# A change to a kernel

A Trainium2 kernel in raw Bass. Each change is traced through the code before it is run; then its result is given, and at the end why.

## The inputs

From the reference program:

~~~python
D_MODEL = 1024
BATCH = 1
SEQ = 256
DEPTH = 2
MEM_LEN = 256
N_BRANCHES = 4
MIX_WIDTH = D_MODEL // N_BRANCHES
HEAD_DIM = 64
MIX_HEADS = MIX_WIDTH // HEAD_DIM
NSA_CMP_LEN = 32
NSA_CMP_STRIDE = 16
NSA_SLC_LEN = 64
NSA_TOP_N = 8
NSA_WINDOW = 512
Q_BLOCK = 128
FORCE_BONUS = 1e4
N_BUCKETS = 32
MAX_DISTANCE = 128
RET_CHUNK = 128
ROPE_BASE = 10000.0
RET_NORM_EPS = 1e-5
RWKV_DECAY_LORA = 32
RWKV_AAA_LORA = 32
RWKV_GATE_LORA = 64
RWKV_GN_EPS = 64e-5
RWKV_SIZES = (MIX_WIDTH, MIX_WIDTH, MIX_WIDTH, RWKV_DECAY_LORA, RWKV_AAA_LORA, RWKV_GATE_LORA)
RWKV_COLS = sum(RWKV_SIZES)
CONV_WIDTH = 3
XA_HEADS = 4
XA_HEAD_DIM = D_MODEL // XA_HEADS
D_FF = 4 * D_MODEL
IN_SIZES = (MIX_WIDTH, 6 * HEAD_DIM, 3 * MIX_HEADS, 4 * MIX_WIDTH, RWKV_COLS, 3 * MIX_WIDTH, N_BRANCHES * D_MODEL)
IN_COLS = sum(IN_SIZES)
RMS_EPS = 1e-6
NEG_INF = -1e30
N_EVEN = (DEPTH + 1) // 2
N_ODD = DEPTH // 2
EPS = 1e-6
LRU_WIDTH = D_MODEL // 2
LRU_BLOCKS = 8
CONV_W = 4
LRU_C = 8.0
def setup_inputs(seed=0):
    out = dict(first_inputs(seed))
    for name, value in second_inputs(seed + 1).items():
        if name != "x":
            out[name + "_2"] = value
    return out
def setup_inputs(seed=0):
    import zlib
    import numpy as np
    out = dict(_drawn_inputs(seed))
    spreads = {}
    factors = {'nsa_cmp_pe': 5.785,
     'ret_norm_g': 5.321,
     'rwkv_w2': 3.366,
     'rwkv_a0': 2.883,
     'rwkv_k_k': 5.744,
     'rwkv_k_a': 4.569,
     'rwkv_ln_g': 5.78,
     'rwkv_ln_b': 6.197,
     'ln_xa_pre': 2.961,
     'ln_xa_post': 2.781,
     'ln_mlp_pre': 3.108,
     'ln_mlp_post': 3.304,
     'norm_mix_2': 6.098,
     'norm_ffn_2': 5.494,
     'norm_final_2': 8.184,
     'ev_conv_b_2': 6.596,
     'ev_ga_w_2': 3.684,
     'ev_ga_b_2': 27.174,
     'ev_gx_b_2': 8.0,
     'ev_f_b_2': 62.812,
     'od_gate_b_2': 8.0,
     'od_head_norm_2': 25.347}
    for name, (base, spread) in spreads.items():
        noise = np.random.default_rng([zlib.crc32(name.encode()), seed]).standard_normal(out[name].shape)
        drawn = base * np.exp(spread * noise) if base else spread * noise
        out[name] = jnp.asarray(drawn.astype(out[name].dtype))
    for name, factor in factors.items():
        out[name] = (out[name] * factor).astype(out[name].dtype)
    return out
~~~

## The kernel

This version passes the check below. Parts that the changes do not touch are left out, as marked.

~~~python
import math
from contextlib import ExitStack
import numpy as np
import concourse.bass as bass
from concourse import mybir
F32 = mybir.dt.float32
U32 = mybir.dt.uint32
I32 = mybir.dt.int32
ALU = mybir.AluOpType
ACT = mybir.ActivationFunctionType
AX = mybir.AxisListType.X
P = 128
# ... lines 13 to 23 left out
UNIT = 1024
# ... lines 25 to 31 left out
NEXP = 8
BIG, SMALL = 128, 64
PAIRS = NEXP // 2
STEP = 256
UPS = FFE // STEP
LEVELS = [2, 4, 8, 16, 32, 64]
SIDE = (0, 1, 3, 2)
C_IDENT, C_EPS, C_RMASK, C_LEVEL, C_M1T, C_PAIR, C_SEL, C_IOTA, C_TMASK, C_CAUSAL, C_COS, C_SIN, C_ONES, C_ZEROS, C_BEFORE, C_W = np.cumsum(
    [0, 128, 1, 128, 128 * len(LEVELS), 128, 128, NEXP * 128, BIG, 1, P + T, NT * 32, NT * 32, 128, 128, 128]).tolist()
def bucket(d):
    half = NBUCKET // 2
# ... lines 43 to 177 left out
        self.sem = ctx.enter_context(nc.semaphore(name))
# ... lines 179 to 185 left out
def build(nc, a, out):
# ... lines 187 to 193 left out
    def sem(name):
        return count_of(name).sem
    def value(s, count):
        return count if loop.reg is None else loop.reg * s.per_round + count
    def up(name, by=1):
        s = count_of(name)
        s.posted += by
        if loop.reg is not None:
            loop.touched[(s, "")] = s.per_round
        return by
    def at(name):
        return value(count_of(name), count_of(name).posted)
    def due(who, name, by=1):
        s = count_of(name)
        s.taken[who] = s.taken.get(who, 0) + by
        if loop.reg is not None:
            loop.touched[(s, who)] = s.per_round
        return value(s, s.taken[who])
# ... lines 212 to 229 left out
    with ctx:
        x = sb("x", [P, NT, D])
        hT = sb("hT", [P, KD, T])
        fbT = sb("fbT", [P, 8 * UNIT])
# ... lines 234 to 240 left out
        slabB = sb("slabB", [P, 2, 2048])
        work = sb("work", [P, 16 * UNIT])
        cst = sb("cst", [P, C_W])
        resets = sb("resets", [P, HC, CH])
        ps = ctx.enter_context(nc.psum_tensor("ps", [P, 8, 512], F32))
        stat = sb("stat", [P, 64])
        st2 = sb("st2", [P, 64])
        def U(n, units=1, off=0, size=None, parts=P):
            size = units * UNIT if size is None else size
            return work[0:parts, n * UNIT + off:n * UNIT + off + size]
        def banks(b, n=1, parts=P):
            return ps[0:parts, b:b + n, :].rearrange("p b c -> p (b c)")
        ident = cst[:, C_IDENT:C_IDENT + 128]
        pair_ones = cst[:, C_PAIR:C_PAIR + P]
        zeros = cst[:, C_ZEROS:C_ZEROS + 128]
        sel = cst[0:NEXP, C_SEL:C_SEL + NEXP * 128].rearrange("p (e m) -> p e m", e=NEXP)
        causal = [cst[:, C_CAUSAL + n * P:C_CAUSAL + n * P + (n + 1) * P] for n in range(NT)]
# ... lines 258 to 266 left out
        lng, lnb, w2s, a2s, g2s = (param(n, "p (l c) -> p l c", l=DEPTH) for n in ("lng", "lnb", "w2s", "a2s", "g2s"))
        convw = param("convw", "p (l j k) -> p l j k", l=DEPTH, j=3)
        convw2 = param("convw2", "p (j k) -> p j k", j=4)
        vec2 = {n: prm[:, PARAM_AT[n]:PARAM_AT[n] + 4] for n in VEC2}
# ... lines 271 to 287 stand in the diff
            return U(g % 2, off=256, size=P)
        def hidden_a_sums(g):
            return U(g % 2, off=384, size=4 * SMALL).rearrange("p (q c) -> p q c", q=4)
        def silu_a(g):
# ... lines 292 to 303 left out
        down_a_sums = merged.rearrange("p k t -> p (k t)").rearrange("p (i z n) -> p i z n", i=4, z=2)
        def slot_sums(p):
            return hT[:, 4 * (p % 2):4 * (p % 2) + 4, :].rearrange("p i (k c) -> p i k c", k=4)
        def extras(g):
# ... lines 308 to 313 stand in the diff
            return U(5, off=512 * (p % 2), size=NT * (BIG + SMALL)).rearrange("p (t c) -> p t c", t=NT)
        def slots_a(p):
            return U(8 + 4 * (p % 2)).rearrange("p (k c) -> p k c", k=KD)
        def slots_b(p):
            return U(13, off=512 * (p % 2), size=512).rearrange("p (k c) -> p k c", k=KD)
        pick_gate = U(7, size=768).rearrange("p (s t c) -> p s t c", s=3, t=NT)
        spread = U(9, size=768).rearrange("p (s t) -> p s t", s=3)
        y_a, y_b = U(10).rearrange("p (s b n) -> p s b n", s=2, b=2), U(11, size=512)
        y_1, y_2, y_3 = U(11, off=512, size=256), U(11, off=768, size=256), U(9, off=768, size=256)
        def halves_of(n, half=0):
# ... lines 324 to 340 left out
        rw_out = banks(6, 2).rearrange("p (r w n x) -> p r w n x", r=2, w=2, n=NT)
# ... lines 342 to 399 left out
        def fox_scores_of(g):
            n = 512 * (g // 2 + 1)
            return banks(0, 2)[:, 512 * g * (g < 2):512 * g * (g < 2) + n].rearrange("p (h s) -> p h s", h=4)
# ... lines 403 to 405 left out
        class Ring:
            def __init__(self, name, bufs, used=None):
                self.name, self.bufs, self.used = name, bufs, used or f"{name}_used"
                self.loaded = self.taken = 0
                self.ends = []
            def load(self, sp, parts, end=None):
                n, b = self.loaded, self.loaded % len(self.bufs)
                self.loaded += 1
                self.ends.append(end or (self.used, 1))
                if n >= len(self.bufs):
                    name, by = self.ends[n - len(self.bufs)]
                    sp.wait_ge(sem(name), due("sp", name, by))
                full = f"{self.name}_full{b}"
                for dst, src in parts:
                    sp.dma_start(dst(self.bufs[b]), src).then_inc(sem(full), up(full, 16))
            def take(self, pe, parts=1):
                b = self.taken % len(self.bufs)
                self.taken += 1
                full = f"{self.name}_full{b}"
                pe.wait_ge(sem(full), due("pe", full, 16 * parts))
# ... lines 426 to 432 stand in the diff
            n = dict(slabs)[c0] - c0
            return (lambda s: s[:, 0:KD * n]), block_of(w, start_of(slabs, c0), KD * n)
# ... lines 435 to 441 stand in the diff
        block = ctx.enter_context(nc.Block())
        @block.sync
        def _(sp):
            def linear(w, n, ends, first=0):
                for c0, end in zip(range(first, n, 512), ends):
                    ringA.load(sp, [cols(w, slabs_of(n), c0)], end)
# ... lines 448 to 451 left out
            def ffn_steps(steps, gated, w13, w2, last=None):
                for n in range(steps + 1):
                    if n < steps and gated:
                        ringA.load(sp, [(whole, w13[n])], ("hidden_psum", 2) if n < plain_steps(gated) else ("up_products", 4))
                    elif n < steps and n % 2 == 0:
                        ringA.load(sp, [(whole, w13[n // 2])], ("hidden_psum", 4) if n < plain_steps(gated) else ("up_products", 4))
                    if n:
                        ringB.load(sp, [(whole, w2[n - 1])], last if n == steps else None)
            for t in range(NT):
                sp.dma_start(x[:, t, :], a["x"][0, t * P:(t + 1) * P, :]).then_inc(sem(f"x_loaded{t}"), up(f"x_loaded{t}", 16))
                if t == 0:
                    sp.dma_start(cst[:, 0:C_RMASK], a["consts"][:, 0:C_RMASK]).then_inc(sem("ident_loaded"), up("ident_loaded", 16))
            sp.dma_start(prm[:, 0:GAIN_W], a["params"][:, 0:GAIN_W]).then_inc(sem("gains_loaded"), up("gains_loaded", 16))
            for l in range(DEPTH):
                w = a["w_in"][l]
                for c0, n in ((0, 4), (KS0, 3)):
                    ringA.load(sp, [cols(w, IN_SLABS, c0)], groups(n))
                ringA.load(sp, [(lambda s: s[:, 0:3 * CMP_STRIDE * HD], a["nsa_cmp_w"][l])], ("cmp_psum", 1))
                for c0, n in ((RET0, 2), (RET0 + 512, 2), (CONV0, 2), (CONV0 + 512, 1), (RWKV0, 4), (RWKV0 + 512, 3)):
                    ringA.load(sp, [cols(w, IN_SLABS, c0)], groups(n))
# ... lines 472 to 522 left out
        def _(pool):
# ... lines 524 to 538 left out
            with nc.allow_non_contiguous_dma(reason="rows for every partition"):
                pool.wait_ge(sem("slabA_full0"), 16)
                pool.dma_start(cst[:, C_RMASK:C_W], a["consts"][:, C_RMASK:C_W]).then_inc(sem("consts_loaded"), up("consts_loaded", 16))
# ... lines 542 to 545 left out
                pool.dma_start(fbT[:, 0:2048], a["bias"]).then_inc(sem("bias_table"), up("bias_table", 16))
                pool.dma_start(fbT[:, 2048:4096], a["decay"]).then_inc(sem("decay_loaded"), up("decay_loaded", 16))
                first = True
                for l in range(DEPTH):
                    for n in posts:
# ... lines 551 to 555 left out
                        pool.dma_start(gainrow[:, :], row(a[n][l], P)).then_inc(sem("gainrow_loaded"), up("gainrow_loaded", 16))
                pool.wait_ge(sem("nsa_done"), due("pool", "nsa_done", DEPTH))
                pool.dma_start(fbT[:, 0:1024], a["lru_gate_w"]).then_inc(sem("lru_gate_loaded"), up("lru_gate_loaded", 16))
                for src in (a["od_head_norm_2"][0], a["norm_final_2"]):
                    pool.wait_ge(sem("gainrow_used"), due("pool", "gainrow_used"))
                    pool.dma_start(gainrow[:, :], row(src, P)).then_inc(sem("gainrow_loaded"), up("gainrow_loaded", 16))
        @block.tensor
        def _(pe):
# ... lines 564 to 592 left out
            def seven(w, tokens, ws, ts_, turned=False):
# ... lines 594 to 599 left out
                for part in (factors[0:4], factors[4:7]):
                    g = next_bank()
                    for c, (lhs, rhs) in enumerate(part):
                        if c == 2 and len(part) == 4:
                            pe.wait_ge(sem("sums_ready"), due("pe", "sums_ready"))
# ... lines 605 to 1011 left out
            def ffn(steps, gated, edges):
# ... lines 1013 to 1023 left out
                def up_products(i, w, s, part):
# ... lines 1025 to 1030 left out
                    bank = up_bank(i, w, part, steps)
                    if bank > 1:
                        pe.wait_ge(sem("sums_ready"), due("pe", "sums_ready"))
                    elif (i, w, part) != (begun, 0, 0):
                        pe.wait_ge(sem("products_out"), due("pe", "products_out"))
                    for c, (lhs, rhs) in enumerate(factors[4 * part:4 * part + 4]):
                        if c == 2 and part == 0:
                            pe.wait_ge(sem("sums_ready"), due("pe", "sums_ready"))
# ... lines 1039 to 1041 left out
                def down_products(i, w2, c0, c1):
                    he, hs, ws = hidden_of_step(i), hidden_sums(i), down_sums(i)
                    if c0 == 0:
                        pe.wait_ge(sem("sums_ready"), due("pe", "sums_ready", 2))
# ... lines 1046 to 1052 left out
                def rows_of(i, w2, t):
                    he = U(i % 2, size=512).rearrange("p (j t) -> p j t", j=2)
# ... lines 1055 to 1079 left out
                for i in range(begun, steps - 1):
                    s = up_slab(i)
                    up_products(i, 0, s, 0)
                    w2 = down_slab()
# ... lines 1084 to 1102 left out
                if not gated:
                    pe.wait_ge(sem("sums_ready"), due("pe", "sums_ready"))
# ... lines 1105 to 1110 left out
                if not gated:
                    pe.wait_ge(sem("sums_ready"), due("pe", "sums_ready"))
                rows_of(i - 1, w2_[0], 1).then_inc(sem("slabB_used"), up("slabB_used"))
                rows_of(i, w2_[1], 1).then_inc(sem(edges), up(edges))
            def dense_pair():
                for n in range(2 * UPS + 1):
# ... lines 1117 to 1124 left out
                    if n:
                        w2 = down_rings[(n - 1) % 2].take(pe).rearrange("p (j n) -> p j n", j=2)
                        he = U((n - 1) % 2, size=512).rearrange("p (j t) -> p j t", j=2)
# ... lines 1128 to 1230 left out
            out_rows(0, 1, range(KD // 2, KD)).then_inc(sem("sum_psum"), up("sum_psum"))
# ... lines 1232 to 1238 left out
            out_rows(1, 1, range(KD // 2, KD)).then_inc(sem("sum_psum"), up("sum_psum"))
# ... lines 1240 to 1315 left out
            def up_a(g, part):
# ... lines 1317 to 1324 left out
                for c, (lhs, rhs) in enumerate(factors[4 * part:4 * part + 4]):
                    if c == 2 and part == 0:
                        pe.wait_ge(sem("sums_ready"), due("pe", "sums_ready"))
                    for k in range(4):
                        for z in range(2):
                            last = mm(ps[SMALL * z:SMALL * (z + 1), 0, c * P:(c + 1) * P], lhs[:, k, :], rhs[:, k, z * P:(z + 1) * P], start=(k == 0), stop=(k == 3))
                done = "up_a" if part else "up_products"
                last.then_inc(sem(done), up(done))
            def up_b(g):
                s, xs = up_rings[1].take(pe), slots_b(g // UPS)
                v = s.rearrange("p (w k n) -> p k w n", w=2, k=KD)
                for k in range(KD):
                    for j in range(2):
                        last = mm(ps[SMALL * j:SMALL * (j + 1), 1, 0:2 * P].rearrange("p (w n) -> p w n", w=2), xs[:, k, :], v[:, k, :, j * P:(j + 1) * P],
                                  start=(k == 0), stop=(k == KD - 1))
                last.then_inc(sem("up_b"), up("up_b"))
            def down_a(g):
                w2 = down_rings[0].take(pe).rearrange("p (j z b n) -> p j b z n", j=2, z=2, b=2)
                he, hs, ws = hidden_a(g), hidden_a_sums(g), down_a_sums
                pe.wait_ge(sem("sums_ready"), due("pe", "sums_ready", 2))
                if g and g % UPS == 0:
                    pe.wait_ge(sem("pair_summed"), due("pe", "pair_summed", 2))
                for c, (lhs, rhs) in enumerate(((he[:, 0, 0, :], w2[:, 0, 0]), (he[:, 0, 1, :], w2[:, 1, 0]), (hs[:, 3, :], w2[:, 1, 1]), (he[:, 1, 1, :], ws[:, 3]),
                                                (hs[:, 0, :], ws[:, 0]), (hs[:, 1, :], ws[:, 1]), (hs[:, 2, :], ws[:, 2]))):
                    for z in range(2):
# ... lines 1350 to 1355 stand in the diff
                pe.wait_ge(sem("hidden_a"), due("pe", "hidden_a"))
                for half in range(2):
                    tr(ps[:, 7, half * P:(half + 1) * P], rows_a(g)[:, half, :], P)
                pe.wait_ge(sem("rows_b"), due("pe", "rows_b"))
                tr(ps[:, 7, 2 * P:3 * P], rows_b(g), P).then_inc(sem("turned_b"), up("turned_b"))
            def down_b(g):
                w2 = down_rings[1].take(pe).rearrange("p (j n) -> p j n", j=2)
                if (g + 1) % UPS not in extras(g + 1):
                    pe.wait_ge(sem("hidden_b"), due("pe", "hidden_b"))
                he = hidden_b(g).rearrange("p (j c) -> p j c", j=2)
                for j in range(2):
                    for half in range(2):
                        last = mm(ps[SMALL * half:SMALL * (half + 1), 6, :], he[:, j, :], w2[:, j, half * 512:(half + 1) * 512],
                                  start=(g % UPS == 0 and j == 0), stop=(g % UPS == UPS - 1 and j == 1))
                last.then_inc(sem("down_b"), up("down_b"))
            def gather(p, first, bank):
                for i in range(2):
                    k = first + i
                    for t in range(NT):
                        last = mm(slots_psum(bank, 1)[:, 0, i, :], hrows[:, t, k * P:(k + 1) * P], pick(p)[:, t, :], start=(t == 0), stop=(t == NT - 1))
# ... lines 1376 to 1382 left out
            def extra(g):
                p, i = divmod(g, UPS)
# ... lines 1385 to 1390 left out
                if p < PAIRS - 1:
                    if i == 8:
                        pe.wait_ge(sem("picked"), due("pe", "picked", 2 * NT))
                    if i >= 8 and i in extras(g):
                        gather(p + 1, 2 * (i - 8), 7)
# ... lines 1396 to 1426 stand in the diff
            with pe.If(fullest <= 8 * BIG):
                pe.wait_ge(sem("picked"), due("pe", "picked", 2 * NT))
                for j in range(4):
                    gather(0, 2 * j, 4 + j)
                for g in range(PAIRS * UPS):
                    p, i = divmod(g, UPS)
# ... lines 1433 to 1443 left out
                    up_a(g, 1)
                    if g:
                        down_a(g - 1)
# ... lines 1447 to 1453 stand in the diff
                r.taken = n
            with pe.Else():
                seed()
                pe.wait_ge(sem("ranked"), due("pe", "ranked"))
                for t in range(NT):
                    last = tr(ps[0:NEXP, 1, t * P:(t + 1) * P], gates_r[:, t, :], P)
                last.then_inc(sem("router_T_psum"), up("router_T_psum"))
                gatesT = U(4, off=64, size=T, parts=NEXP)
                pe.wait_ge(sem("router_T"), due("pe", "router_T"))
                for e in range(NEXP):
# ... lines 1464 to 1466 left out
                with pe.Fori(0, PAIRS) as p:
                    enter(p)
                    dense_pair()
                    leave(PAIRS)
                close("sum_psum")
        @block.scalar
        def _(act):
# ... lines 1474 to 1476 left out
            def take():
                act.wait_ge(sem("proj_ready"), due("act", "proj_ready"))
                b = proj["act"] % PROJ
                proj["act"] += 1
                return ps[:, b, :]
# ... lines 1482 to 1530 left out
            def after(name, post, order=(0, 1)):
                load_root()
                for t in order:
# ... lines 1534 to 1536 left out
                    act.wait_ge(sem("norm_in"), due("act", "norm_in"))
# ... lines 1538 to 1578 left out
            for l in range(DEPTH):
# ... lines 1580 to 1677 left out
                for t in range(NT):
                    act.wait_ge(sem("cross_out_psum"), due("act", "cross_out_psum"))
                    nc.scalar.activation(xo[:, :, t * P:(t + 1) * P], banks(2 * t, 2).rearrange("p (c t) -> p c t", c=KD), ACT.Copy).then_inc(sem("cross_out"), up("cross_out"))
# ... lines 1681 to 1711 left out
            for w, n in enumerate(("ev_ga_b_2", "ev_gx_b_2")):
                for c in range(4):
                    done = "lru_sigmoids" if w and c == 3 else "act_order"
                    nc.scalar.activation(lru[w][:, c * T:(c + 1) * T], banks(4 + 2 * w, 2)[:, c * T:(c + 1) * T], ACT.Sigmoid, bias=vec2[n][:, c:c + 1]).then_inc(sem(done), up(done))
# ... lines 1716 to 1739 left out
            def fox_turned(g):
                act.wait_ge(sem("fox_turned"), due("act", "fox_turned"))
                n = 512 * (g // 2 + 1)
                nc.scalar.activation(fox_PT(g), banks(6, 2)[:, 512 * (g == 1):512 * (g == 1) + n], ACT.Copy).then_inc(sem("fox_PT"), up("fox_PT"))
# ... lines 1744 to 1834 left out
        def _(dve):
# ... lines 1836 to 1867 left out
            def norm_columns(gain, dst, t):
                for half in range(2):
# ... lines 1870 to 1872 left out
                    if gain is None:
# ... lines 1874 to 1877 left out
            def post_residual(t):
                inv_rms(stat[:, 8 + t:9 + t])
                if t == 0:
                    dve.wait_ge(sem("gainrow_loaded"), due("dve", "gainrow_loaded", 16))
                done = "gainrow_used" if t else "dve_order"
                v.scalar_tensor_tensor(U(13), banks(4 + 2 * t, 2), stat[:, 8 + t:9 + t], gainrow[:, :], ALU.mult, ALU.mult).then_inc(sem(done), up(done))
# ... lines 1884 to 1892 stand in the diff
                    residual(t)
                    norm_rows(x, hrows, t)
                    norm_columns(gain, hT, t)
            def softmax(n, scale, table, factor=None, b=4, after=None):
                S3 = U(0)[:, 0:4 * n].rearrange("p (h s) -> p h s", h=4)
                p = banks(b, 2)[:, 0:4 * n].rearrange("p (h s) -> p h s", h=4)
                dve.wait_ge(sem("scores"), due("dve", "scores"))
                if table is None:
# ... lines 1901 to 1909 left out
                if factor is not None:
# ... lines 1911 to 1914 left out
                if after is not None:
# ... lines 1916 to 1918 left out
                v.tensor_copy(U(1)[0:w, 0:cols_], banks(6, 2, w)[:, 0:cols_]).then_inc(sem("weightsT_ready"), up("weightsT_ready"))
                dve.wait_ge(sem("weightsT_ready"), at("weightsT_ready"))
            def ffn(steps, gated, gate=None):
                for i in range(steps):
                    for j in range(2):
                        b = 2 * (i % 2) + j
                        he, a1 = U(i % 2, off=j * T, size=T), U(2 + b, size=T)
                        dve.wait_ge(sem("hidden_act"), due("dve", "hidden_act"))
                        if not gated:
                            v.tensor_tensor(he, a1, a1, ALU.mult).then_inc(sem("hidden_ready"), up("hidden_ready"))
                            dve.wait_ge(sem("hidden_ready"), at("hidden_ready"))
                        elif gate is None:
                            v.tensor_tensor(he, a1, ps[:, b, T:2 * T], ALU.mult).then_inc(sem("hidden_ready"), up("hidden_ready"))
                            dve.wait_ge(sem("hidden_ready"), at("hidden_ready"))
                        else:
                            v.tensor_tensor(a1, a1, gate(i % 2), ALU.mult).then_inc(sem("gate_order"), up("gate_order"))
                            dve.wait_ge(sem("gate_order"), at("gate_order"))
                            v.tensor_tensor(he, a1, ps[:, b, T:2 * T], ALU.mult).then_inc(sem("hidden_ready"), up("hidden_ready"))
# ... lines 1937 to 1944 left out
            def block_sums(dst, w):
# ... lines 1946 to 1950 left out
                v.tensor_tensor(dst[:, 3], a12, dst[:, 1], ALU.subtract).then_inc(sem("sums_ready"), up("sums_ready"))
                dve.wait_ge(sem("sums_ready"), at("sums_ready"))
# ... lines 1953 to 1965 left out
            def ffn_products(steps, gated):
# ... lines 1967 to 1974 left out
                def down_sums_of(i):
                    w2, ws = loaded(ringB, slab2 + i).rearrange("p (j h n) -> p j h n", j=2, h=2), down_sums(i)
                    sub(ws[:, 0, :], w2[:, 0, 1, :], w2[:, 0, 0, :])
                    sub(ws[:, 1, :], w2[:, 1, 1, :], ws[:, 0, :])
                    sub(ws[:, 2, :], w2[:, 1, 1, :], w2[:, 0, 1, :])
                    v.tensor_tensor(ws[:, 3, :], w2[:, 1, 0, :], ws[:, 1, :], ALU.subtract).then_inc(sem("sums_ready"), up("sums_ready"))
                    dve.wait_ge(sem("sums_ready"), at("sums_ready"))
                def hidden_sums_of(i):
                    he, hs = hidden_of_step(i), hidden_sums(i)
# ... lines 1984 to 1986 left out
                    v.tensor_tensor(hs[:, 3, :], he[:, 2, :], hs[:, 1, :], ALU.subtract).then_inc(sem("sums_ready"), up("sums_ready"))
                    dve.wait_ge(sem("sums_ready"), at("sums_ready"))
                def plain(i):
                    for j in range(2):
                        he, a1 = U(i % 2, off=j * T, size=T), U(2 + 2 * (i % 2) + j, size=T)
                        dve.wait_ge(sem("hidden_act"), due("dve", "hidden_act"))
                        other = ps[:, plain_bank(i, j, gated), T:2 * T] if gated else a1
                        v.tensor_tensor(he, a1, other, ALU.mult).then_inc(sem("hidden_ready"), up("hidden_ready"))
# ... lines 1995 to 2006 left out
                def hidden(i, done="dve_order"):
                    he, a1 = U(i % 2, size=512), U(2 + i % 2, size=512)
                    combine(i, gated, hidden_of_step(i))
                    if gated:
                        dve.wait_ge(sem("hidden_act"), due("dve", "hidden_act"))
                        v.tensor_tensor(he, he, a1, ALU.mult).then_inc(sem(done), up(done))
                    else:
                        v.scalar_tensor_tensor(he, he, 0.0, he, ALU.max, ALU.mult).then_inc(sem(done), up(done))
                    dve.wait_ge(sem(done), at(done))
                sum_1, sum_2, sum_3 = U(12, size=512), U(12, off=512, size=512), U(13, size=512)
                def first_tokens():
# ... lines 2018 to 2022 left out
                    v.tensor_tensor(ps[:, 5, :], ps[:, 5, :], sum_3, ALU.add).then_inc(sem("sums_ready"), up("sums_ready"))
                    dve.wait_ge(sem("sums_ready"), at("sums_ready"))
                def second_tokens():
                    add(sum_3, ps[:, 3, :], sum_2)
                    add(ps[:, 6, :], ps[:, 6, :], sum_3)
                    v.tensor_tensor(ps[:, 7, :], ps[:, 7, :], sum_3, ALU.add).then_inc(sem("sums_ready"), up("sums_ready"))
                    dve.wait_ge(sem("sums_ready"), at("sums_ready"))
# ... lines 2030 to 2075 left out
            for l in range(DEPTH):
# ... lines 2077 to 2354 left out
                for t in range(NT):
                    dve.wait_ge(sem("weightsT_psum"), due("dve", "weightsT_psum"))
                    v.tensor_copy(cross_PT(t), banks(4 + 2 * t, 2)).then_inc(sem("weightsT_ready"), up("weightsT_ready"))
# ... lines 2358 to 2494 left out
            v.tensor_copy(U(14), banks(6, 2)).then_inc(sem("gla_in_sbuf"), up("gla_in_sbuf"))
            dve.wait_ge(sem("gla_in_sbuf"), at("gla_in_sbuf"))
            def gla_out(n):
# ... lines 2498 to 2501 left out
                if n == 0:
                    dve.wait_ge(sem("gainrow_loaded"), due("dve", "gainrow_loaded", 16))
                v.tensor_tensor(gla_o[:, n, :], gla_o[:, n, :], gainrow[:, :], ALU.mult).then_inc(sem("gla_in_sbuf"), up("gla_in_sbuf"))
                dve.wait_ge(sem("gla_in_sbuf"), at("gla_in_sbuf"))
            def gla_columns(n):
                dve.wait_ge(sem("gla_in_psum"), due("dve", "gla_in_psum"))
                v.tensor_copy(merged[:, :, n * P:(n + 1) * P], banks(4 + 2 * n, 2).rearrange("p (k t) -> p k t", k=KD)).then_inc(sem("gla_in_sbuf"), up("gla_in_sbuf"))
# ... lines 2509 to 2538 left out
            v.max_index(expert_u, by_size, key).then_inc(sem("experts_ranked"), up("experts_ranked"))
            dve.wait_ge(sem("experts_ranked"), at("experts_ranked"))
            stt(most, by_size[0:1, PAIRS:PAIRS + 1], float(BIG // SMALL), by_size[0:1, 0:1], ALU.mult, ALU.max)
            v.tensor_copy(most_int, most).then_inc(sem("most_known"), up("most_known"))
# ... lines 2543 to 2556 left out
            def pick_b(p):
                r = PAIRS + p
                for t in range(NT):
                    v.tensor_scalar(pick(p)[:, t, BIG:BIG + SMALL], slots_iota[:, 0:SMALL], slot_r[:, t, r:r + 1], chosen_r[:, t, r:r + 1], ALU.is_equal, ALU.mult).then_inc(sem("picked"), up("picked"))
# ... lines 2561 to 2571 left out
            in_order_of_rank(4, 6).then_inc(sem("ranked"), up("ranked"))
            dve.wait_ge(sem("ranked"), at("ranked"))
            fullest = dve.value_load(most_int, min_val=0, max_val=4096)
            before_branch = counts_now()
            with dve.If(fullest <= 8 * BIG):
# ... lines 2577 to 2588 left out
                def then(ins):
                    ins.then_inc(sem("gate_order"), up("gate_order"))
                    dve.wait_ge(sem("gate_order"), at("gate_order"))
                def take_slots(p, first, bank, n):
                    dve.wait_ge(sem("slots_a_psum"), due("dve", "slots_a_psum", n))
                    src, ks = slots_psum(bank, n), slice(first, first + 2 * n)
                    gains = gain[:, ks, :].rearrange("p (b k) o -> p b k o", k=2)
                    then(v.tensor_tensor(slots_a(p)[:, ks, :].rearrange("p (b k) c -> p b k c", k=2), src[:, :, :, 0:BIG], gains.broadcast_to([P, n, 2, BIG]), ALU.mult))
                    v.tensor_tensor(slots_b(p)[:, ks, :].rearrange("p (b k) c -> p b k c", k=2), src[:, :, :, BIG:BIG + SMALL], gains.broadcast_to([P, n, 2, SMALL]), ALU.mult).then_inc(sem("slots_a"), up("slots_a"))
                    dve.wait_ge(sem("slots_a"), at("slots_a"))
                def take_spread(s0, n):
                    dve.wait_ge(sem("slots_a_psum"), due("dve", "slots_a_psum"))
                    v.tensor_copy(spread[:, s0:s0 + n, :].rearrange("p s t -> p (s t)"), ps[:, 7, 0:n * T]).then_inc(sem("slots_a"), up("slots_a"))
                    dve.wait_ge(sem("slots_a"), at("slots_a"))
                def sums_of_slots(p):
                    xs, d = slots_a(p).rearrange("p (h k) c -> p h k c", h=2), slot_sums(p)
                    b11, b12, b21, b22 = xs[:, 0, :, 0:SMALL], xs[:, 0, :, SMALL:BIG], xs[:, 1, :, 0:SMALL], xs[:, 1, :, SMALL:BIG]
                    then(v.tensor_tensor(d[:, 0], b12, b11, ALU.subtract))
                    then(v.tensor_tensor(d[:, 1], b22, d[:, 0], ALU.subtract))
                    then(v.tensor_tensor(d[:, 2], b22, b12, ALU.subtract))
                    then(v.tensor_tensor(d[:, 3], b21, d[:, 1], ALU.subtract))
                def up_slab_of(g):
                    dve.wait_ge(sem(f"up_a_full{g % 2}"), 16 * (g // 2 + 1))
                    w = up_rings[0].bufs[g % 2].rearrange("p (w h k n) -> p w h k n", w=2, h=2, k=4)
                    return w[:, 0, 0], w[:, 0, 1], w[:, 1, 0], w[:, 1, 1]
                def first_up_sums(g):
                    a11, a12, a21, a22 = up_slab_of(g)
                    then(v.tensor_tensor(up_a_sums(0), a21, a22, ALU.add))
                    then(v.tensor_tensor(up_a_sums(1), up_a_sums(0), a11, ALU.subtract))
                def second_up_sums(g):
                    a11, a12, a21, a22 = up_slab_of(g)
# ... lines 2620 to 2630 stand in the diff
                def turned(g, b_first):
                    dve.wait_ge(sem("turned_b"), due("dve", "turned_b"))
                    if not b_first:
                        then(v.tensor_copy(hidden_a(g).rearrange("p s j c -> p (s j c)"), ps[:, 7, 0:2 * P]))
# ... lines 2635 to 2641 stand in the diff
                    then(v.tensor_tensor(hs[:, 2, :], he[:, 0, 0, :], he[:, 1, 0, :], ALU.subtract))
                    v.tensor_tensor(hs[:, 3, :], he[:, 0, 1, :], hs[:, 1, :], ALU.subtract).then_inc(sem("sums_ready"), up("sums_ready"))
                    dve.wait_ge(sem("sums_ready"), at("sums_ready"))
                def join_up():
                    p, d = products_a, joined_a
                    then(v.tensor_tensor(d[:, 0:4:3, :], p[:, 1:4:2, :], p[:, 0:1, :].broadcast_to([P, 2, P]), ALU.add))
                    then(v.tensor_tensor(both_a, p[:, 2:5:2, :], d[:, 3:4, :].broadcast_to([P, 2, P]), ALU.add))
                    then(v.tensor_tensor(d[:, 1:3, :], both_a, p[:, 5:7, :], ALU.add))
                    v.tensor_tensor(d[:, 3, :], both_a[:, 1, :], p[:, 2, :], ALU.add).then_inc(sem("gate_sums"), up("gate_sums"))
                    dve.wait_ge(sem("gate_sums"), at("gate_sums"))
                def take_y_a():
                    then(v.tensor_copy(y_1, gathered_a(0)))
                    then(v.tensor_tensor(y_a[:, 0, 0, :], gathered_a(1), y_1, ALU.add))
                    then(v.tensor_tensor(y_2, gathered_a(5), y_1, ALU.add))
                    then(v.tensor_tensor(y_1, gathered_a(4), y_2, ALU.add))
# ... lines 2657 to 2662 stand in the diff
                def take_y_b():
                    dve.wait_ge(sem("down_b"), due("dve", "down_b", UPS))
                    v.tensor_copy(y_b, ps[:, 6, :]).then_inc(sem("y_b"), up("y_b"))
                    dve.wait_ge(sem("y_b"), at("y_b"))
# ... lines 2667 to 2670 left out
                for g in range(PAIRS * UPS):
                    p, i = divmod(g, UPS)
                    if g > 1:
                        dve.wait_ge(sem("down_a"), due("dve", "down_a"))
                    if p and i == 1:
                        take_y_a()
                        take_y_b()
                    if g:
                        down_sums_of(g - 1)
                        turned(g - 1, False)
                    if p and i == 1:
                        for t in (1, 0):
                            dve.wait_ge(sem("pair_sums"), due("dve", "pair_sums"))
                            v.tensor_tensor(x[:, t, :], x[:, t, :], banks(2 + 2 * t, 2), ALU.add).then_inc(sem("pair_summed"), up("pair_summed"))
                            dve.wait_ge(sem("pair_summed"), at("pair_summed"))
                    dve.wait_ge(sem("products_out"), due("dve", "products_out"))
                    if g + 1 < PAIRS * UPS:
# ... lines 2688 to 2691 left out
                    if p < PAIRS - 1:
# ... lines 2693 to 2703 left out
                    if p < PAIRS - 1:
# ... lines 2705 to 2708 left out
                    if g + 1 < PAIRS * UPS:
                        second_up_sums(g + 1)
                    dve.wait_ge(sem("silu_a"), due("dve", "silu_a"))
                    v.tensor_tensor(rows_a(g), silu_a(g), joined_a[:, 2:4, :], ALU.mult).then_inc(sem("hidden_a"), up("hidden_a"))
                    dve.wait_ge(sem("hidden_a"), at("hidden_a"))
# ... lines 2714 to 2724 stand in the diff
                v.tensor_copy(U(4, off=64, size=T, parts=NEXP), ps[0:NEXP, 1, 0:T]).then_inc(sem("router_T"), up("router_T"))
                dve.wait_ge(sem("router_T"), at("router_T"))
                dve.wait_ge(sem("router_rows_psum"), due("dve", "router_rows_psum"))
                grows = U(6, 2).rearrange("p (e t) -> p e t", e=NEXP)
                v.tensor_copy(U(6, 2), banks(0, 4)).then_inc(sem("router_rows"), up("router_rows"))
                dve.wait_ge(sem("router_rows"), at("router_rows"))
                with dve.Fori(0, PAIRS) as p:
# ... lines 2732 to 2740 stand in the diff
                dve.wait_ge(sem("result_rows"), at("result_rows"))
_INS = ['x', 'mem', 'ln_mix_pre', 'w_in', 'nsa_cmp_w', 'nsa_cmp_pe', 'rel_bias', 'ret_norm_g', 'rwkv_mu', 'rwkv_w0',
        'rwkv_w2', 'rwkv_a0', 'rwkv_a2', 'rwkv_g2', 'rwkv_k_k', 'rwkv_k_a', 'rwkv_r_k', 'rwkv_ln_g', 'rwkv_ln_b',
        'conv_w', 'w_branch', 'w_mix_out', 'ln_mix_post', 'ln_xa_pre', 'ln_mem', 'xa_wq', 'xa_wkv', 'xa_wo',
# ... lines 2745 to 2749 left out
def kernel(**inputs):
# ... lines 2751 to 2758 left out
    for key, value in arrays.items():
        args[key[3:]] = nc.dram_tensor(key, value.shape, _mybir.dt.from_np(value.dtype), kind="ExternalInput").ap()
# ... lines 2761 to 2764 left out
~~~

## The check

Each version is built for the chip and then run in the instruction-level simulator with its race detector on. The run must end, and the outputs must be finite and agree with the reference within bounds. A version can fail by a data race, a semaphore race, a deadlock, NaN or inf, wrong values, a read of memory that it has not written, or a refusal by the build. The simulator fills memory that was never written with NaN and refuses most reads of bytes that still belong to an earlier tile.

## Change 1, to the kernel above

~~~diff
--- before.py
+++ after.py
@@ -271,17 +271,18 @@
         fb = prm[0:8, PARAM_AT["fb"]:PARAM_AT["fb"] + 1]
         gw2 = prm[0:16, PARAM_AT["gw2"]:PARAM_AT["gw2"] + 512]
         routw = param("routw", "p (k e) -> p k e", k=KD)
-        routed = fbT[:, 6144:6192].rearrange("p (q e) -> p q e", q=6)
-        ranked = fbT[:, 6192:6240].rearrange("p (q r) -> p q r", q=6)
+        tables = cst[:, C_LEVEL:C_LEVEL + P * len(LEVELS)]
+        routed = tables[:, 0:48].rearrange("p (q e) -> p q e", q=6)
+        ranked = tables[:, 48:96].rearrange("p (q r) -> p q r", q=6)
         slot, chosen, gates = (routed[:, 2 * i:2 * i + 2, :] for i in range(3))
         slot_r, chosen_r, gates_r = (ranked[:, 2 * i:2 * i + 2, :] for i in range(3))
-        of_rank = fbT[:, 6240:6304].rearrange("p (r e) -> p r e", r=NEXP)
-        by_rank = fbT[:, 6304:6688].rearrange("p (q r e) -> p q r e", q=6, r=NEXP)
-        load, key, by_size, rank_f = (fbT[:, 6688 + 8 * i:6696 + 8 * i] for i in range(4))
-        expert_u = fbT[:, 6720:6728].bitcast(U32)
-        expert = fbT[0:1, 6720:6728].bitcast(I32)
-        most = fbT[0:1, 6728:6729]
-        most_int = fbT[0:1, 6729:6730].bitcast(I32)
+        of_rank = tables[:, 96:160].rearrange("p (r e) -> p r e", r=NEXP)
+        by_rank = tables[:, 160:544].rearrange("p (q r e) -> p q r e", q=6, r=NEXP)
+        load, key, by_size, rank_f = (tables[:, 544 + 8 * i:552 + 8 * i] for i in range(4))
+        expert_u = tables[:, 576:584].bitcast(U32)
+        expert = tables[0:1, 576:584].bitcast(I32)
+        most = tables[0:1, 584:585]
+        most_int = tables[0:1, 585:586].bitcast(I32)
         def hidden_a(g):
             return U(g % 2, size=2 * BIG).rearrange("p (s j c) -> p s j c", s=2, j=2)
         def hidden_b(g):
@@ -308,6 +309,8 @@
             return (5, 6, 8, 9, 10, 11) if g < (PAIRS - 1) * UPS else (5, 6)
         def slots_psum(bank, n):
             return ps[:, bank:bank + n, 0:2 * (BIG + SMALL)].rearrange("p b (k c) -> p b k c", k=2)
+        def last_sums(t):
+            return 6 * t
         def gathered_a(c):
             return ps[:, 2 + c // 2, 256 * (c % 2):256 * (c % 2 + 1)]
         def pick(p):
@@ -426,7 +429,7 @@
                 return self.bufs[b]
         ringA, ringB = (Ring(n, [buf[:, i, :] for i in range(2)]) for n, buf in (("slabA", slabA), ("slabB", slabB)))
         up_rings = (Ring("up_a", [slabA[:, 0, :], slabA[:, 1, :]], "up_a"), Ring("up_b", [fbT[:, 0:4096]], "up_b"))
-        down_rings = (Ring("down_a", [slabB[:, 0, :], slabB[:, 1, :]], "down_a"), Ring("down_b", [fbT[:, 4096:6144]], "down_b"))
+        down_rings = (Ring("down_a", [slabB[:, 0, :], slabB[:, 1, :]], "down_a"), Ring("down_b", [fbT[:, 4096:6144], fbT[:, 6144:8192]], "down_b"))
         def block_of(w, start, width, parts=P):
             return bass.AP(tensor=w.tensor, offset=w.offset + start, ap=[[width, parts], [1, width]])
         def cols(w, slabs, c0):
@@ -435,7 +438,7 @@
         def kview(slab, n):
             return slab[:, 0:KD * n].rearrange("p (k n) -> p k n", k=KD)
         for name, by in (("up_a_full0", 16 * UPS // 2), ("up_a_full1", 16 * UPS // 2), ("up_b_full0", 16 * UPS),
-                         ("down_a_full0", 16 * UPS // 2), ("down_a_full1", 16 * UPS // 2), ("down_b_full0", 16 * UPS),
+                         ("down_a_full0", 16 * UPS // 2), ("down_a_full1", 16 * UPS // 2), ("down_b_full0", 16 * UPS // 2), ("down_b_full1", 16 * UPS // 2),
                          ("up_a", UPS), ("up_b", UPS), ("down_a", UPS), ("down_b", UPS), ("hidden_psum", 4 * UPS), ("hidden_act", 4 * UPS),
                          ("hidden_ready", 4 * UPS), ("gate_order", 4 * UPS)):
             count_of(name).per_round = by
@@ -1350,6 +1353,22 @@
                         last = mm(gathered_a(c)[SMALL * z:SMALL * (z + 1), :], lhs, rhs[:, z, :],
                                   start=(g % UPS == 0 and c % 2 == 0), stop=(g % UPS == UPS - 1), skip_group_check=True)
                 last.then_inc(sem("down_a"), up("down_a"))
+            def last_down_a():
+                g = PAIRS * UPS - 1
+                w2 = down_rings[0].take(pe).rearrange("p (j z b n) -> p j b z n", j=2, z=2, b=2)
+                he, hs, ws = hidden_a(g), hidden_a_sums(g), down_a_sums
+                pe.wait_ge(sem("turned_a"), due("pe", "turned_a"))
+                for c, lhs, rhs in ((0, he[:, 0, 0, :], w2[:, 0, 0]), (1, he[:, 0, 1, :], w2[:, 1, 0]), (5, hs[:, 1, :], ws[:, 1]), (4, hs[:, 0, :], ws[:, 0]),
+                                    (6, hs[:, 2, :], ws[:, 2]), (2, hs[:, 3, :], w2[:, 1, 1]), (3, he[:, 1, 1, :], ws[:, 3])):
+                    if c == 5:
+                        pe.wait_ge(sem("sums_ready"), due("pe", "sums_ready"))
+                    if c == 6:
+                        pe.wait_ge(sem("sums_ready"), due("pe", "sums_ready"))
+                    for z in range(2):
+                        last = mm(gathered_a(c)[SMALL * z:SMALL * (z + 1), :], lhs, rhs[:, z, :], start=False, stop=True, skip_group_check=True)
+                    if c in (1, 4, 6):
+                        last.then_inc(sem("last_products"), up("last_products"))
+                last.then_inc(sem("down_a"), up("down_a"))
             def turn(g):
                 if g % UPS in extras(g):
                     pe.wait_ge(sem("slots_a"), due("pe", "slots_a"))
@@ -1396,31 +1415,31 @@
             def spread_a(bank, t, s, start):
                 for z in range(2):
                     r = slice(SMALL * z, SMALL * (z + 1))
-                    last = mm(ps[:, bank + 2 * t + z, :], spread[r, s, t * P:(t + 1) * P], y_a[r, s].rearrange("p b n -> p (b n)"), start=start, stop=False, skip_group_check=True)
+                    last = mm(ps[:, bank + z, :], spread[r, s, t * P:(t + 1) * P], y_a[r, s].rearrange("p b n -> p (b n)"), start=start, stop=False, skip_group_check=True)
                 return last
             def spread_b(bank, t, start):
                 for half in range(2):
                     r = slice(SMALL * half, SMALL * (half + 1))
-                    last = mm(ps[:, bank + 2 * t + half, :], spread[r, 2, t * P:(t + 1) * P], y_b[r, :], start=start, stop=False, skip_group_check=True)
+                    last = mm(ps[:, bank + half, :], spread[r, 2, t * P:(t + 1) * P], y_b[r, :], start=start, stop=False, skip_group_check=True)
                 return last
             def scatter():
                 pe.wait_ge(sem("y_a"), due("pe", "y_a", 2))
                 for t in (1, 0):
                     for s in range(2):
-                        spread_a(2, t, s, s == 0)
+                        spread_a(2 + 2 * t, t, s, s == 0)
                 pe.wait_ge(sem("y_b"), due("pe", "y_b"))
                 for t in (1, 0):
-                    spread_b(2, t, False).then_inc(sem("pair_sums"), up("pair_sums"))
+                    spread_b(2 + 2 * t, t, False).then_inc(sem("pair_sums"), up("pair_sums"))
             def last_scatter():
                 pe.wait_ge(sem("y_b"), due("pe", "y_b"))
-                spread_b(4, 1, True)
+                for t in (1, 0):
+                    spread_b(last_sums(t), t, True)
                 pe.wait_ge(sem("y_a"), due("pe", "y_a"))
-                spread_a(4, 1, 0, False)
+                for t in (1, 0):
+                    spread_a(last_sums(t), t, 0, False)
                 pe.wait_ge(sem("y_a"), due("pe", "y_a"))
-                spread_a(4, 1, 1, False).then_inc(sem("sum_psum"), up("sum_psum"))
-                spread_b(4, 0, True)
-                spread_a(4, 0, 0, False)
-                spread_a(4, 0, 1, False).then_inc(sem("sum_psum"), up("sum_psum"))
+                for t in (1, 0):
+                    spread_a(last_sums(t), t, 1, False).then_inc(sem("sum_psum"), up("sum_psum"))
             pe.wait_ge(sem("most_known"), due("pe", "most_known"))
             fullest = pe.value_load(most_int, min_val=0, max_val=4096)
             before_branch, slabs_before = counts_now(), [r.taken for r in up_rings + down_rings]
@@ -1447,7 +1466,7 @@
                         down_b(g - 1)
                 turn(PAIRS * UPS - 1)
                 down_b(PAIRS * UPS - 1)
-                down_a(PAIRS * UPS - 1)
+                last_down_a()
                 last_scatter()
             go_back(before_branch)
             for r, n in zip(up_rings + down_rings, slabs_before):
@@ -1884,9 +1903,9 @@
                 dve.wait_ge(sem(done), at(done))
                 v.tensor_tensor(x[:, t, :], x[:, t, :], U(13), ALU.add).then_inc(sem("norm_in"), up("norm_in"))
                 dve.wait_ge(sem("norm_in"), at("norm_in"))
-            def plain_residual(t):
+            def plain_residual(t, bank=None):
                 dve.wait_ge(sem("sum_psum"), due("dve", "sum_psum"))
-                v.tensor_tensor(x[:, t, :], x[:, t, :], banks(4 + 2 * t, 2), ALU.add).then_inc(sem("norm_in"), up("norm_in"))
+                v.tensor_tensor(x[:, t, :], x[:, t, :], banks(4 + 2 * t if bank is None else bank, 2), ALU.add).then_inc(sem("norm_in"), up("norm_in"))
                 dve.wait_ge(sem("norm_in"), at("norm_in"))
             def next_norm(residual, gain):
                 for t in range(NT):
@@ -2620,11 +2639,18 @@
                     then(v.tensor_tensor(up_a_sums(2), a11, a21, ALU.subtract))
                     v.tensor_tensor(up_a_sums(3), a12, up_a_sums(1), ALU.subtract).then_inc(sem("sums_ready"), up("sums_ready"))
                     dve.wait_ge(sem("sums_ready"), at("sums_ready"))
+                def down_slab_of(g):
+                    dve.wait_ge(sem(f"down_a_full{g % 2}"), 16 * (g // 2 + 1))
+                    return down_rings[0].bufs[g % 2].rearrange("p (j z b n) -> p j b z n", j=2, z=2, b=2), down_a_sums
                 def down_sums_of(g):
-                    dve.wait_ge(sem(f"down_a_full{g % 2}"), 16 * (g // 2 + 1))
-                    w2, ws = down_rings[0].bufs[g % 2].rearrange("p (j z b n) -> p j b z n", j=2, z=2, b=2), down_a_sums
+                    first_down_sums(g)
+                    second_down_sums(g)
+                def first_down_sums(g):
+                    w2, ws = down_slab_of(g)
                     then(v.tensor_tensor(ws[:, 0], w2[:, 0, 1], w2[:, 0, 0], ALU.subtract))
                     then(v.tensor_tensor(ws[:, 1], w2[:, 1, 1], ws[:, 0], ALU.subtract))
+                def second_down_sums(g):
+                    w2, ws = down_slab_of(g)
                     then(v.tensor_tensor(ws[:, 2], w2[:, 1, 1], w2[:, 0, 1], ALU.subtract))
                     v.tensor_tensor(ws[:, 3], w2[:, 1, 0], ws[:, 1], ALU.subtract).then_inc(sem("sums_ready"), up("sums_ready"))
                     dve.wait_ge(sem("sums_ready"), at("sums_ready"))
@@ -2635,7 +2661,8 @@
                     v.tensor_copy(hidden_b(g), ps[:, 7, 2 * P:3 * P]).then_inc(sem("hidden_b"), up("hidden_b"))
                     dve.wait_ge(sem("hidden_b"), at("hidden_b"))
                     if b_first:
-                        then(v.tensor_copy(hidden_a(g).rearrange("p s j c -> p (s j c)"), ps[:, 7, 0:2 * P]))
+                        v.tensor_copy(hidden_a(g).rearrange("p s j c -> p (s j c)"), ps[:, 7, 0:2 * P]).then_inc(sem("turned_a"), up("turned_a"))
+                        dve.wait_ge(sem("turned_a"), at("turned_a"))
                     he, hs = hidden_a(g), hidden_a_sums(g)
                     then(v.tensor_tensor(hs[:, 0, :], he[:, 1, 0, :], he[:, 1, 1, :], ALU.add))
                     then(v.tensor_tensor(hs[:, 1, :], hs[:, 0, :], he[:, 0, 0, :], ALU.subtract))
@@ -2657,6 +2684,23 @@
                     v.tensor_tensor(y_a[:, 0, 1, :], gathered_a(2), y_1, ALU.add).then_inc(sem("y_a"), up("y_a"))
                     dve.wait_ge(sem("y_a"), at("y_a"))
                     then(v.tensor_tensor(y_3, gathered_a(6), y_2, ALU.add))
+                    then(v.tensor_tensor(y_a[:, 1, 0, :], gathered_a(3), y_3, ALU.add))
+                    v.tensor_tensor(y_a[:, 1, 1, :], gathered_a(4), y_3, ALU.add).then_inc(sem("y_a"), up("y_a"))
+                    dve.wait_ge(sem("y_a"), at("y_a"))
+                def take_last_y_a():
+                    def product():
+                        dve.wait_ge(sem("last_products"), due("dve", "last_products"))
+                    product()
+                    then(v.tensor_copy(y_1, gathered_a(0)))
+                    then(v.tensor_tensor(y_a[:, 0, 0, :], gathered_a(1), y_1, ALU.add))
+                    product()
+                    then(v.tensor_tensor(y_2, gathered_a(5), y_1, ALU.add))
+                    then(v.tensor_tensor(y_1, gathered_a(4), y_2, ALU.add))
+                    product()
+                    then(v.tensor_tensor(y_3, gathered_a(6), y_2, ALU.add))
+                    dve.wait_ge(sem("down_a"), due("dve", "down_a"))
+                    v.tensor_tensor(y_a[:, 0, 1, :], gathered_a(2), y_1, ALU.add).then_inc(sem("y_a"), up("y_a"))
+                    dve.wait_ge(sem("y_a"), at("y_a"))
                     then(v.tensor_tensor(y_a[:, 1, 0, :], gathered_a(3), y_3, ALU.add))
                     v.tensor_tensor(y_a[:, 1, 1, :], gathered_a(4), y_3, ALU.add).then_inc(sem("y_a"), up("y_a"))
                     dve.wait_ge(sem("y_a"), at("y_a"))
@@ -2714,11 +2758,15 @@
                     if p < PAIRS - 1 and i == 11:
                         sums_of_slots(p + 1)
                 dve.wait_ge(sem("down_a"), due("dve", "down_a"))
-                down_sums_of(PAIRS * UPS - 1)
-                turned(PAIRS * UPS - 1, True)
+                last = PAIRS * UPS - 1
+                first_down_sums(last)
+                turned(last, True)
+                second_down_sums(last)
                 take_y_b()
-                dve.wait_ge(sem("down_a"), due("dve", "down_a"))
-                take_y_a()
+                take_last_y_a()
+                dve.wait_ge(sem("gainrow_loaded"), due("dve", "gainrow_loaded", 16))
+                for t in (1, 0):
+                    plain_residual(t, last_sums(t))
             go_back(before_branch)
             with dve.Else():
                 dve.wait_ge(sem("router_T_psum"), due("dve", "router_T_psum"))
@@ -2732,9 +2780,9 @@
                     enter(p)
                     ffn(2 * UPS, True, lambda side: U(6, 2)[:, bass.ds(p * T + side * PAIRS * T, T)])
                     leave(PAIRS)
-            dve.wait_ge(sem("gainrow_loaded"), due("dve", "gainrow_loaded", 16))
-            for t in (1, 0):
-                plain_residual(t)
+                dve.wait_ge(sem("gainrow_loaded"), due("dve", "gainrow_loaded", 16))
+                for t in (1, 0):
+                    plain_residual(t)
             for t in (1, 0):
                 inv_rms(stat[:, t:t + 1])
                 v.scalar_tensor_tensor(x[:, t, :], x[:, t, :], stat[:, t:t + 1], gainrow[:, :], ALU.mult, ALU.mult).then_inc(sem("result_rows"), up("result_rows"))
~~~

### Trace

1. The diff, hunk by hunk.
- Router tables move from `fbT[:, 6144:6730]` to `tables`, columns 0 to 586 of the `C_LEVEL` part of `cst`.
- `last_sums(t)` is 0 or 6.
- The `down_b` ring gains `fbT[:, 6144:8192]` as a second buffer, and `down_b_full0`/`down_b_full1` each get `16 * UPS // 2` per round.
- `last_down_a` replaces the last `down_a`. It uses `turned_a`, `sums_ready` twice, `last_products` and PSUM banks 2 to 5.
- `spread_a`/`spread_b` take a bank already resolved. `last_scatter` uses banks 6,7 and 0,1.
- `plain_residual` takes a bank.
- `down_sums_of` is split, `turned` posts `turned_a`, and `take_last_y_a` is new.
- The tail of the If is reordered, and the final residuals move into both branches.

2. Space of the tables. `C_LEVEL` is 0+128+1+128 = 257 and its width is 128·6 = 768. The offsets run 0:48, 48:96, 96:160, 160:544, 544 to 576 for four eights, 576:584, 584, 585. The last column is 585 < 768, so `C_M1T` at 1025 is untouched. The bitcasts are of four-byte elements, so every start is element-aligned.

3. Are level constants needed after the router writes them? `C_LEVEL` arrives once, by the pool DMA that posts `consts_loaded`. Its readers stand in left-out lines; the name and `LEVELS = [2, ..., 64]` give a mask per level, and no printed line of the router, the If or the Else reads it. The printed branch code uses `ident`, `slots_iota`, and the tables only. The order of the last level read against the first table write lies in left-out lines, so nothing printed shows a fault.

4. Does `fbT[:, 6144:8192]` still hold something when slab 1 lands? The printed uses of `fbT` are 0:4096 for `bias_table` and `decay`, 0:1024 for the LRU gate, 0:4096 for `up_b`, 4096:6144 for `down_b`, and the tables that have moved. Readers such as `pick_b` take `slot_r` and `chosen_r`, which are now in `cst`. The `sp` loads are left out, so their gate cannot be tested here.

5. Ring arithmetic with two buffers. Load 0 goes to buffer 0, load 1 to buffer 1, and load 2 waits `down_b` ≥ 1, which is `down_b(0)` done with buffer 0. A middle load n waits for n−1 completions, which covers slab n−2. `take` for g waits `down_b_full{g % 2}` at 16·(g//2+1). Two DMAs in flight have separate semaphores, which is what the Trainium skill's DMA page asks. In the Else, `down_rings[(n - 1) % 2]` over 2·UPS steps gives the ring UPS takes per round, UPS/2 per buffer, the 16·UPS//2 declared. `down_a`, with two buffers, already has that number. The wait is looser than before, so it adds no cycle.

6. Last trip on the vector side. The `down_a` wait after the loop covers product last−1, so `down_a_sums` is free. `first_down_sums` writes ws0 and ws1 without posting `sums_ready`. `turned(last, True)` waits `turned_b`, posts `hidden_b`, then `turned_a`, then hs0 to hs3 and `sums_ready`. `second_down_sums` writes ws2, ws3 and posts `sums_ready` again. Each vector read after write has a wait through `then` or an explicit `at`.

7. Last trip on the tensor side. `down_b(last)` waits `hidden_b`, since (g+1)%UPS = 0 is not in the extras. `last_down_a` waits `turned_a`, so c = 0 and 1 have their `he`. At c = 5 one `sums_ready` means hs0..hs3, and ws0, ws1 came earlier on the same engine with waits. c = 4 uses hs0, ws0. At c = 6 the second post covers ws2, ws3, and c = 2 and 3 follow. Two takes equal the two taken at once before. The operand pairs for c = 0..6 match those of `down_a` one for one.

8. Accumulation. In the last product g % UPS is UPS−1, so `down_a` would have used start=False and stop=True; the new call does so. The starts were made at g % UPS == 0 with c even. Changing the order clears no bits.

9. Can the vector reads collide with the tensor writes? c 0,1 are bank 2; 2,3 bank 3; 4,5 bank 4; 6 bank 5. The first `last_products` follows c = 1, and the vector reads bank 2 while the tensor writes 4, 5, 3. The second follows c = 4, after 5, and bank 4 gets no more writes. The third follows 6, and bank 5 is finished. Bank 3 is read only after `down_a`. `take_y_b` reads bank 6 and `turned` reads bank 7, neither of them written by `last_down_a`. Matmuls complete in program order by the TensorE page, so each post covers its predecessors.

10. Values. y_1 = g0; y_a00 = g1+y_1; y_2 = g5+y_1; y_1 = g4+y_2; y_3 = g6+y_2; y_a01 = g2+y_1; then g3+y_3 and g4+y_3. These are the sums of `take_y_a`, and y_1 is overwritten only after y_a00 and y_2. The first `y_a` post covers both s = 0 blocks, the second both s = 1 blocks, as the two waits need.

11. `last_scatter` banks. t = 1 writes 6 and 7 after `y_b`; the bank 6 copy and the bank 7 copies precede that post. t = 0 writes 0 and 1. Can bank 0 or 1 still be read? `turn(last)` waited `hidden_a`, which follows `silu_a` and the join, and `rows_b`, the result drawn from bank 1. Those reads are behind it. Row tile 0 always writes the even bank and row tile 64 the odd bank, so the PSUM hazard of two row tiles in one bank does not arise. The first write has start=True over 512 columns, and the later ones add.

12. The residual. `sum_psum` number one follows t = 1, so the vector reads 6,7 while the tensor finishes 0,1. `bank is None` lets bank 0 through for t = 0. The scalar engine's final norm waits `norm_in`; its scratch target is left out, so it cannot be tested against banks 0 and 1. x[:, t, :] had its previous update before `pair_summed`.

13. Counts over the branch. `norm_in` rises by 2 in each branch from the same base, `go_back` standing between them, as before for the scalar waits. `gainrow_loaded` and `sum_psum` are taken once and twice in each. `last_products` has three posts and three waits, `turned_a` one post and one wait on the tensor engine. Neither is used in the Else. The ordinary `scatter` passes `2 + 2 * t`, the old sum.

14. Weighing. No printed line gives a fault. The riskiest new access is `spread_b(0, 0, True)` into banks 0,1, closed by `pe.wait_ge(sem("rows_b"), ...)` and `hidden_a` in `turn`. What remains are unseen users of 6730:8192 of `fbT` and of the level constants. The forecast is that this version passes.

Verdict before the run: it passes the check (chance of passing: 82 in 100).

### Result

The version passed the check. It also gave the right result on a Trainium2 chip.

## Why change 1 passed

A near version failed with a data race:

~~~text
PsumBankConflict: PSUM bank conflict (core 0): DVE READ(ps) and the earlier PE WRITE(ps) both use PSUM bank 4, partitions 0-31, and nothing orders them: the earlier instruction is PE instruction #10781 and engine DVE is only synchronized with PE instructions through #10780.
Prior Instruction I-14299 :  PE Matmult out=[dt.float32@ps_set+2048:[[4096, 64], [1, 256]]] in=[dt.float32@merged_set:[[2048, 128], [1, 256]], dt.float32@work_set+1408:[[16384, 128], [1, 64]]] start_tensor_calc=False stop_tensor_calc=True tile_size=(128, 64) tile_position=(0, 0) 
[cut]
~~~

From that version to this one:

~~~diff
--- before.py
+++ after.py
@@ -1359,7 +1359,7 @@
                 he, hs, ws = hidden_a(g), hidden_a_sums(g), down_a_sums
                 pe.wait_ge(sem("turned_a"), due("pe", "turned_a"))
-                for c, lhs, rhs in ((0, he[:, 0, 0, :], w2[:, 0, 0]), (1, he[:, 0, 1, :], w2[:, 1, 0]), (2, hs[:, 3, :], w2[:, 1, 1]), (5, hs[:, 1, :], ws[:, 1]),
-                                    (4, hs[:, 0, :], ws[:, 0]), (6, hs[:, 2, :], ws[:, 2]), (3, he[:, 1, 1, :], ws[:, 3])):
-                    if c == 2:
+                for c, lhs, rhs in ((0, he[:, 0, 0, :], w2[:, 0, 0]), (1, he[:, 0, 1, :], w2[:, 1, 0]), (5, hs[:, 1, :], ws[:, 1]), (4, hs[:, 0, :], ws[:, 0]),
+                                    (6, hs[:, 2, :], ws[:, 2]), (2, hs[:, 3, :], w2[:, 1, 1]), (3, he[:, 1, 1, :], ws[:, 3])):
+                    if c == 5:
                         pe.wait_ge(sem("sums_ready"), due("pe", "sums_ready"))
                     if c == 6:
@@ -1367,5 +1367,5 @@
                     for z in range(2):
                         last = mm(gathered_a(c)[SMALL * z:SMALL * (z + 1), :], lhs, rhs[:, z, :], start=False, stop=True, skip_group_check=True)
-                    if c in (1, 5, 4, 6):
+                    if c in (1, 4, 6):
                         last.then_inc(sem("last_products"), up("last_products"))
                 last.then_inc(sem("down_a"), up("down_a"))
@@ -2696,11 +2696,10 @@
                     product()
                     then(v.tensor_tensor(y_2, gathered_a(5), y_1, ALU.add))
-                    product()
                     then(v.tensor_tensor(y_1, gathered_a(4), y_2, ALU.add))
-                    v.tensor_tensor(y_a[:, 0, 1, :], gathered_a(2), y_1, ALU.add).then_inc(sem("y_a"), up("y_a"))
-                    dve.wait_ge(sem("y_a"), at("y_a"))
                     product()
                     then(v.tensor_tensor(y_3, gathered_a(6), y_2, ALU.add))
                     dve.wait_ge(sem("down_a"), due("dve", "down_a"))
+                    v.tensor_tensor(y_a[:, 0, 1, :], gathered_a(2), y_1, ALU.add).then_inc(sem("y_a"), up("y_a"))
+                    dve.wait_ge(sem("y_a"), at("y_a"))
                     then(v.tensor_tensor(y_a[:, 1, 0, :], gathered_a(3), y_3, ALU.add))
                     v.tensor_tensor(y_a[:, 1, 1, :], gathered_a(4), y_3, ALU.add).then_inc(sem("y_a"), up("y_a"))
~~~

The easiest place to break is the overlap of `take_last_y_a` with `last_down_a`. The rule comes from the PSUM page: two engines must not touch one bank and quadrant at once, even at different columns. Since `gathered_a(c)` lies in bank `2 + c // 2`, products 4 and 5 share bank 4, and products 2 and 3 share bank 3.

The near version posted after c = 5 with `if c in (1, 5, 4, 6)`. The vector engine could then read `gathered_a(5)` while c = 4 was still being written. The message fits: `ps_set+2048` is 4·512, the first half of bank 4, and `work_set+1408` is 1024+384, hs 0 of an odd step. The write is therefore c = 4, z = 0, PE #10781, with DVE ordered only through #10780. The DVE read is likely the one giving `y_2`, as the message names only `ps`.

This version posts with `if c in (1, 4, 6)`, so one `product()` covers both halves of bank 4 before `y_2` and `y_1`.

Bank 3 had the same shape: the near version read `gathered_a(2)` before the `down_a` wait, with c = 3 still to come (not run as a separate failure). Here both products of bank 3 come last and `dve.wait_ge(sem("down_a"), due("dve", "down_a"))` precedes that read.

The trace in hindsight. The forecast was right. Step 9 decided it: it grouped the seven products by bank and showed that each post comes after the bank's last write. The near version failed on that very grouping. 

Steps 3 and 4 rested on left-out lines for the level constants and the loads into `fbT[:, 6144:8192]`, and step 12 for the scalar engine's scratch. Step 11 also leaned on them, for the readers of banks 0 and 1 before `hidden_a` and `rows_b`. The simulator run met no race at any of these places. The chip run gave the right result, which separately shows no harm in that run.

To carry over. When a reader on another engine is allowed to start between the matmuls of a series, group the outputs by PSUM bank and check that each post follows the last write to every bank and quadrant the reader then touches, not merely the write of the columns it reads, unless the tensor engine waits for that reader before it writes the bank again.
